# Interleaving norm, value-transpose and early branch work into the matmul streams of the prompt/decode trunk, with a separate staging buffer for one key weight

A Trainium2 kernel in Tile, reviewed for correctness before it was run.

## The reference

~~~python
import jax, jax.numpy as jnp
from jax import lax
import numpy as np
D_MODEL = 1024
BATCH = 1
SEQ = 1024
DEPTH = 2
DEC_BATCH = 1
DEC_SEQ = 32
PAST_LEN = 512
CHUNK = 64
N_A_LAYERS = DEPTH // 2
N_B_LAYERS = DEPTH - N_A_LAYERS
D_RNN = 1408
N_RG_BLOCKS = 16
RG_BLOCK = D_RNN // N_RG_BLOCKS
CONV_W = 4
LRU_C = 8.0
N_HEADS = 16
N_KV_HEADS = 4
HEAD_DIM = 64
GROUP = N_HEADS // N_KV_HEADS
WINDOW = 128
WINDOW_CHUNKS = WINDOW // CHUNK
ROPE_THETA = 10000.0
EPS = 1e-6
kernel_name = "yoco_rglru_swa_sink_stream_step"
def rmsnorm(x, g):
    xf = x.astype(jnp.float32)
    y = xf * lax.rsqrt(jnp.mean(xf * xf, axis=-1, keepdims=True) + EPS)
    return (y * g.astype(jnp.float32)).astype(x.dtype)
def rope(x, pos):
    half = HEAD_DIM // 2
    inv = ROPE_THETA ** (-jnp.arange(half, dtype=jnp.float32) / half)
    ang = pos.astype(jnp.float32)[:, None] * inv[None, :]
    cos = jnp.cos(ang)[None, :, None, :]
    sin = jnp.sin(ang)[None, :, None, :]
    xf = x.astype(jnp.float32)
    x1, x2 = xf[..., :half], xf[..., half:]
    return jnp.concatenate([x1 * cos - x2 * sin, x2 * cos + x1 * sin], axis=-1).astype(x.dtype)
def rglru_block(x, norm_pre, w_in, conv_w, conv_b, w_r, b_r, w_i, b_i, lam, w_out, norm_post,
                conv_buf, h0):
    B, T, _ = x.shape
    u = rmsnorm(x, norm_pre) @ w_in
    branch, gate = u[..., :D_RNN], u[..., D_RNN:]
    ext = jnp.concatenate([conv_buf.astype(branch.dtype), branch], axis=1)
    conv = conv_b + ext[:, 0:T] * conv_w[0]
    for tap in range(1, CONV_W):
        conv = conv + ext[:, tap:tap + T] * conv_w[tap]
    new_conv = ext[:, -(CONV_W - 1):]
    xb = conv.reshape(B, T, N_RG_BLOCKS, RG_BLOCK)
    r = jax.nn.sigmoid(jnp.einsum('btnc,ncd->btnd', xb, w_r).reshape(B, T, D_RNN) + b_r)
    i = jax.nn.sigmoid(jnp.einsum('btnc,ncd->btnd', xb, w_i).reshape(B, T, D_RNN) + b_i)
    log_a = (-LRU_C * r.astype(jnp.float32)) * jax.nn.softplus(-lam.astype(jnp.float32))
    a = jnp.exp(log_a)
    b = jnp.sqrt(-jnp.expm1(2.0 * log_a)) * (i * conv).astype(jnp.float32)
    b = b.at[:, 0].add(a[:, 0] * h0.astype(jnp.float32))
    def combine(lhs, rhs):
        return (lhs[0] * rhs[0], rhs[0] * lhs[1] + rhs[1])
    _, h = lax.associative_scan(combine, (a, b), axis=1)
    new_h = h[:, -1].astype(x.dtype)
    y = (h.astype(x.dtype) * jax.nn.silu(gate)) @ w_out
    return x + rmsnorm(y, norm_post), new_conv, new_h
def shared_kv(h, norm_kv, w_kv, pos):
    B, T, _ = h.shape
    kv = rmsnorm(h, norm_kv) @ w_kv
    kvw = N_KV_HEADS * HEAD_DIM
    k = rope(kv[..., :kvw].reshape(B, T, N_KV_HEADS, HEAD_DIM), pos)
    v = kv[..., kvw:].reshape(B, T, N_KV_HEADS, HEAD_DIM)
    return k, v
def sink_softmax(s, sink):
    m = jnp.maximum(jnp.max(s, axis=-1, keepdims=True), sink)
    p = jnp.exp(s - m)
    return p / (jnp.sum(p, axis=-1, keepdims=True) + jnp.exp(sink - m))
def attend_prompt(q, k, v, sinks):
    B, S = q.shape[:2]
    NC = S // CHUNK
    qb = q.reshape(B, NC, CHUNK, N_KV_HEADS, GROUP, HEAD_DIM)
    def band(t):
        tp = jnp.pad(t, ((0, 0), (WINDOW, 0), (0, 0), (0, 0)))
        tc = tp.reshape(B, NC + WINDOW_CHUNKS, CHUNK, N_KV_HEADS, HEAD_DIM)
        return jnp.concatenate([tc[:, j:j + NC] for j in range(WINDOW_CHUNKS + 1)], axis=2)
    kb, vb = band(k), band(v)
    scale = HEAD_DIM ** -0.5
    s = jnp.einsum('bnqkgd,bnskd->bnkgqs', qb, kb).astype(jnp.float32) * scale
    key_chunk = (jnp.arange(NC)[:, None]
                 + jnp.repeat(jnp.arange(WINDOW_CHUNKS + 1), CHUNK)[None, :] - WINDOW_CHUNKS)
    valid = key_chunk >= 0
    s = jnp.where(valid[None, :, None, None, None, :], s, -jnp.inf)
    sink = sinks.astype(jnp.float32).reshape(N_KV_HEADS, GROUP)[None, None, :, :, None, None]
    p = sink_softmax(s, sink)
    o = jnp.einsum('bnkgqs,bnskd->bnqkgd', p.astype(vb.dtype), vb)
    return o.reshape(B, S, N_HEADS * HEAD_DIM)
def attend_cached(q, k_all, v_all, sinks):
    B, T = q.shape[:2]
    qg = q.reshape(B, T, N_KV_HEADS, GROUP, HEAD_DIM)
    scale = HEAD_DIM ** -0.5
    s = jnp.einsum('btkgd,bskd->bkgts', qg, k_all).astype(jnp.float32) * scale
    sink = sinks.astype(jnp.float32).reshape(N_KV_HEADS, GROUP)[None, :, :, None, None]
    p = sink_softmax(s, sink)
    o = jnp.einsum('bkgts,bskd->btkgd', p.astype(v_all.dtype), v_all)
    return o.reshape(B, T, N_HEADS * HEAD_DIM)
def swa_block(x, pos, norm_pre, w_in, sinks, w_out, norm_post, k, v, attend):
    B, T, _ = x.shape
    qw = N_HEADS * HEAD_DIM
    u = rmsnorm(x, norm_pre) @ w_in
    q = rope(u[..., :qw].reshape(B, T, N_HEADS, HEAD_DIM), pos)
    o = attend(q, k, v, sinks)
    y = (o * jax.nn.silu(u[..., qw:])) @ w_out
    return x + rmsnorm(y, norm_post)
def run_trunk(x, pos, conv_state, rnn_state, attend, a_w, kv_w, b_w):
    new_conv, new_rnn = [], []
    k = v = None
    for layer in range(DEPTH):
        if layer < N_A_LAYERS:
            x, c, h = rglru_block(x, *[w[layer] for w in a_w], conv_state[layer], rnn_state[layer])
            new_conv.append(c)
            new_rnn.append(h)
        else:
            if layer == N_A_LAYERS:
                k, v = shared_kv(x, kv_w[0], kv_w[1], pos)
            j = layer - N_A_LAYERS
            x = swa_block(x, pos, *[w[j] for w in b_w], k, v, attend)
    return x, jnp.stack(new_conv), jnp.stack(new_rnn), k, v
def setup_inputs(seed: int = 0) -> dict:
    key = jax.random.key(seed)
    ks = jax.random.split(key, 32)
    f32 = jnp.float32
    nrm = lambda k, shape, s: jax.random.normal(k, shape, f32) * s
    u = jax.random.uniform(ks[20], (N_A_LAYERS, D_RNN), f32, 0.9, 0.999)
    a0 = u ** (1.0 / LRU_C)
    lru_lambda = jnp.log(a0) - jnp.log1p(-a0)
    return {
        "x_prompt": nrm(ks[0], (BATCH, SEQ, D_MODEL), 1.0),
        "x_sample": nrm(ks[1], (DEC_BATCH, DEC_SEQ, D_MODEL), 1.0),
        "state_conv": nrm(ks[2], (N_A_LAYERS, DEC_BATCH, CONV_W - 1, D_RNN), 1.0),
        "state_rnn": nrm(ks[3], (N_A_LAYERS, DEC_BATCH, D_RNN), 0.5),
        "cache_k": nrm(ks[4], (DEC_BATCH, WINDOW, N_KV_HEADS, HEAD_DIM), 1.0),
        "cache_v": nrm(ks[5], (DEC_BATCH, WINDOW, N_KV_HEADS, HEAD_DIM), 1.0),
        "norm_pre_a": 1.0 + nrm(ks[6], (N_A_LAYERS, D_MODEL), 0.02),
        "w_in_a": nrm(ks[7], (N_A_LAYERS, D_MODEL, 2 * D_RNN), D_MODEL ** -0.5),
        "conv_w_a": nrm(ks[8], (N_A_LAYERS, CONV_W, D_RNN), CONV_W ** -0.5),
        "conv_b_a": nrm(ks[9], (N_A_LAYERS, D_RNN), 0.01),
        "w_gate_r": nrm(ks[10], (N_A_LAYERS, N_RG_BLOCKS, RG_BLOCK, RG_BLOCK), RG_BLOCK ** -0.5),
        "b_gate_r": nrm(ks[11], (N_A_LAYERS, D_RNN), 0.01),
        "w_gate_i": nrm(ks[12], (N_A_LAYERS, N_RG_BLOCKS, RG_BLOCK, RG_BLOCK), RG_BLOCK ** -0.5),
        "b_gate_i": nrm(ks[13], (N_A_LAYERS, D_RNN), 0.01),
        "lru_lambda": lru_lambda,
        "w_out_a": nrm(ks[14], (N_A_LAYERS, D_RNN, D_MODEL), D_RNN ** -0.5),
        "norm_post_a": 1.0 + nrm(ks[15], (N_A_LAYERS, D_MODEL), 0.02),
        "norm_kv": 1.0 + nrm(ks[16], (D_MODEL,), 0.02),
        "w_kv": nrm(ks[17], (D_MODEL, 2 * N_KV_HEADS * HEAD_DIM), D_MODEL ** -0.5),
        "norm_pre_b": 1.0 + nrm(ks[18], (N_B_LAYERS, D_MODEL), 0.02),
        "w_in_b": nrm(ks[19], (N_B_LAYERS, D_MODEL, 2 * N_HEADS * HEAD_DIM), D_MODEL ** -0.5),
        "attn_sinks": nrm(ks[21], (N_B_LAYERS, N_HEADS), 0.5),
        "w_out_b": nrm(ks[22], (N_B_LAYERS, N_HEADS * HEAD_DIM, D_MODEL), (N_HEADS * HEAD_DIM) ** -0.5),
        "norm_post_b": 1.0 + nrm(ks[23], (N_B_LAYERS, D_MODEL), 0.02),
    }
def reference(x_prompt, x_sample, state_conv, state_rnn, cache_k, cache_v,
              norm_pre_a, w_in_a, conv_w_a, conv_b_a, w_gate_r, b_gate_r, w_gate_i, b_gate_i,
              lru_lambda, w_out_a, norm_post_a, norm_kv, w_kv,
              norm_pre_b, w_in_b, attn_sinks, w_out_b, norm_post_b):
    a_w = (norm_pre_a, w_in_a, conv_w_a, conv_b_a, w_gate_r, b_gate_r, w_gate_i, b_gate_i,
           lru_lambda, w_out_a, norm_post_a)
    kv_w = (norm_kv, w_kv)
    b_w = (norm_pre_b, w_in_b, attn_sinks, w_out_b, norm_post_b)
    bp, sp = x_prompt.shape[0], x_prompt.shape[1]
    zero_conv = jnp.zeros((N_A_LAYERS, bp, CONV_W - 1, D_RNN), x_prompt.dtype)
    zero_rnn = jnp.zeros((N_A_LAYERS, bp, D_RNN), x_prompt.dtype)
    pos_p = jnp.arange(sp)
    y_prompt, p_conv, p_rnn, p_k, p_v = run_trunk(
        x_prompt, pos_p, zero_conv, zero_rnn, attend_prompt, a_w, kv_w, b_w)
    pos_s = PAST_LEN + jnp.arange(x_sample.shape[1])
    def attend_sample(q, k, v, sinks):
        k_all = jnp.concatenate([cache_k.astype(k.dtype), k], axis=1)
        v_all = jnp.concatenate([cache_v.astype(v.dtype), v], axis=1)
        return attend_cached(q, k_all, v_all, sinks)
    y_sample, s_conv, s_rnn, s_k, s_v = run_trunk(
        x_sample, pos_s, state_conv, state_rnn, attend_sample, a_w, kv_w, b_w)
    return (y_prompt, y_sample, p_conv, p_rnn, p_k[:, -WINDOW:], p_v[:, -WINDOW:],
            s_conv, s_rnn, s_k, s_v)
_drawn_inputs = setup_inputs
def setup_inputs(seed=0):
    import zlib
    import numpy as np
    out = dict(_drawn_inputs(seed))
    spreads = {}
    factors = {'b_gate_r': 8.0,
     'b_gate_i': 8.0,
     'norm_post_a': 3.101,
     'norm_kv': 2.819,
     'norm_pre_b': 3.649,
     'attn_sinks': 64.0,
     'norm_post_b': 17.281}
    for name, (base, spread) in spreads.items():
        noise = np.random.default_rng([zlib.crc32(name.encode()), seed]).standard_normal(out[name].shape)
        drawn = base * np.exp(spread * noise) if base else spread * noise
        out[name] = __import__('jax').numpy.asarray(drawn.astype(out[name].dtype))
    for name, factor in factors.items():
        out[name] = (out[name] * factor).astype(out[name].dtype)
    return out
~~~

## The kernel before

This version passed the check below.

Parts that the change does not touch are left out, as marked.

~~~python
from contextlib import ExitStack
import numpy as np
import concourse.bass as bass
import concourse.tile as tile
from concourse import mybir
from concourse.masks import make_identity
F32 = mybir.dt.float32
F32R = mybir.dt.float32r
AF = mybir.ActivationFunctionType
ALU = mybir.AluOpType
AX = mybir.AxisListType
PSUM = bass.MemoryType.PSUM
DRAM = bass.MemoryType.DRAM
P = 128
SEQ, DEC = 1024, 32
TOK = SEQ + DEC
GAP = 3
S0 = SEQ + GAP
W = 1060
EPS = 1e-6
NEG = -1e30
KD = 8
MR = 11
NSA = [(0, 384), (384, 768), (768, W)]
NSB = [(0, 384), (384, 768), (768, TOK)]
OUT = [[(0, 384)], [(384, 768), (SEQ, TOK)], [(768, SEQ)]]
YC = [(0, 384), (384, 800)]
NP_A = 12
BLK = 88
def _neighbours(t):
    left, right = (P * t) % BLK, -(P * (t + 1)) % BLK
    out = []
    if t and left:
        out.append((t - 1, P - left, left))
    if t < MR - 1 and right:
        out.append((t + 1, 0, right))
    return out
PACKED, NATIVE = [], []
for _t in range(MR):
    _n = _neighbours(_t)
    _small = _n if sum(n for _, _, n in _n) <= 64 else [min(_n, key=lambda e: e[2])]
    PACKED.append(_small)
    NATIVE.append(next((s for s, _, _ in _n if s not in [e[0] for e in _small]), None))
def width(parts):
    return sum(c1 - c0 for c0, c1 in parts)
# ... lines 46 to 48 left out
def _trunk(ctx, tc, nc, A):
    V, S, G = nc.vector, nc.scalar, nc.gpsimd
    def pool(name, side="left", bufs=1, **kw):
        return ctx.enter_context(tc.tile_pool(name=name, bufs=bufs, side=side, **kw))
    cst = pool("cst")
    dram = ctx.enter_context(tc.tile_pool(name="dram", bufs=1, space=DRAM))
    psctx = ExitStack()
    psum = psctx.enter_context(tc.tile_pool(name="psum", bufs=8, space=PSUM))
    ring = pool("ring")
    def urgent(offset=300):
        return tc.high_priority(offset=offset)
    def pin(i, on=True):
        return tc.keep_in_program_order(i) if on else i
    def bank(name, tag="mm", bufs=None):
        return psum.tile([P, 512], F32, tag=tag, name=name, bufs=bufs or nbank)
    nbank = 8
    GAIN_ACT = ('qA0', 'qB0', 'kA', 'kB')
    HI_DVE = ('ina13', 'ina14')
    LO_POOL = ('ina3', 'ina4', 'ina5', 'gate0', 'gate1', 'ob0_0', 'ob0_1', 'ob0_2')
    ones = cst.tile([P, P], F32, name="ones")
    V.memset(ones, 1.0 / 1024.0)
    epst = cst.tile([P, 1], F32, name="epst")
    V.memset(epst, EPS)
    wps = bank("warmup")
    for i in range(9):
        nc.tensor.matmul(wps[:, :P], ones, ones, start=True, stop=True)
    warm = cst.tile([P, 1], F32, name="warm")
    S.activation(warm, epst, AF.Tanh)
    gains = cst.tile([P, 5 * KD], F32, name="gains")
    nc.scalar.dma_start(gains, A["gains"])
    pa = cst.tile([P, MR, NP_A], F32, name="pa")
    convst = cst.tile([P, MR, 2, 3], F32, name="convst")
    rnnst = cst.tile([P, MR, 2], F32, name="rnnst")
    hscr = dram.tile([MR, P, W], F32, name="hscr")
    def g_of(which, k):
        return gains[:, which * KD + k:which * KD + k + 1]
    def split(dst_hi, dst_lo, src, lo_eng=None, hi_dve=False, behind=False):
        if hi_dve:
            V.tensor_copy(dst_hi, src)
        else:
            pin(S.activation(dst_hi, src, AF.Copy), behind)
        (lo_eng or V).tensor_tensor(dst_lo, src, dst_hi.bitcast(F32), op=ALU.subtract)
    def split_scaled(dst_hi, dst_lo, src, gain, behind=False):
        pin(S.activation(dst_hi, src, AF.Copy, scale=gain), behind)
        V.scalar_tensor_tensor(dst_lo, src, gain, dst_hi.bitcast(F32), op0=ALU.mult, op1=ALU.subtract)
    def weights(src, kn, name, gain=None):
        out = []
        for k0 in range(0, kn, 4):
            kk = min(4, kn - k0)
            raw = ring.tile([P, 4, P], F32, tag="raw", bufs=4, name=f"raw_{name}_{k0}")
            nc.sync.dma_start(raw[:, :kk, :], src[:, k0:k0 + kk, :])
            if gain is not None and name not in GAIN_ACT:
                with urgent():
                    G.tensor_tensor(raw[:, :kk, :], raw[:, :kk, :],
                                    gains[:, gain * KD + k0:gain * KD + k0 + kk].unsqueeze(2).to_broadcast([P, kk, P]),
                                    op=ALU.mult)
            hi = ring.tile([P, 4, P], F32R, tag="whi", bufs=6, name=f"whi_{name}_{k0}")
            lo = ring.tile([P, 4, P], F32R, tag="wlo", bufs=6, name=f"wlo_{name}_{k0}")
            with urgent():
                if name in GAIN_ACT:
                    for i in range(kk):
                        split_scaled(hi[:, i, :], lo[:, i, :], raw[:, i, :], g_of(gain, k0 + i))
                else:
                    split(hi[:, :kk, :], lo[:, :kk, :], raw[:, :kk, :], G if name in LO_POOL else None, name in HI_DVE)
            out += [(hi[:, i, :], lo[:, i, :]) for i in range(kk)]
        return out
    def mm3(ps, ws, xs, last=True):
        n = len(ws)
        for i, ((wh, wl), (xh, xl)) in enumerate(zip(ws, xs)):
            nc.tensor.matmul(ps, wh, xh, start=i == 0, stop=False)
            nc.tensor.matmul(ps, wh, xl, start=False, stop=False)
            nc.tensor.matmul(ps, wl, xh, start=False, stop=last and i == n - 1)
    def rsqrt_of(dst, sq, tmp_pool, nm, n):
        ps = bank(f"ss_{nm}")
        for i, x in enumerate(sq):
            pin(nc.tensor.matmul(ps[:, :n], ones, x, start=i == 0, stop=i == len(sq) - 1))
        y = tmp_pool(f"y_{nm}")
        t = tmp_pool(f"t_{nm}")
        S.activation(y, ps[:, :n], AF.Abs_reciprocal_sqrt, bias=epst, scale=1.0)
# ... lines 128 to 131 left out
    xpool = xctx.enter_context(tc.tile_pool(name="xpool", bufs=1, side="left"))
    rs = xpool.tile([P, W], F32, name="rs")
    xhi = [xpool.tile([P, W], F32R, name=f"xhi{k}") for k in range(KD)]
    xlo = [xpool.tile([P, W], F32R, name=f"xlo{k}") for k in range(KD)]
    bctx = ExitStack()
    rows = bctx.enter_context(tc.tile_pool(name="rows", bufs=1, side="right"))
    NROW, NS = 24, 3
    def row(name, dt=F32, w=W + 3):
        return rows.tile([P, W + 3], dt, tag="row", bufs=NROW, name=name)[:, :w]
    wts = {}
    def prep_in(m):
        wts[m] = weights(A["w_in_a"][m], KD, f"ina{m}")
    def x_of(c0, c1):
        return [(xhi[k][:, c0:c1], xlo[k][:, c0:c1]) for k in range(KD)]
    conv, chl, ext, gw, pack = {}, {}, {}, {}, {}
    def branch_mm(t, ns=(0, 1, 2)):
        if t not in ext:
            ext[t] = row(f"ext{t}")
            G.memset(ext[t][:, 0:3], 0.0)
        banks = []
        for n in ns:
            c0, c1 = NSA[n]
            ps = bank(f"br{t}_{n}")
            mm3(ps[:, :c1 - c0], wts[t], x_of(c0, c1))
            banks.append((n, ps))
        return banks
    def branch_evac(t, banks):
        for n, ps in banks:
            c0, c1 = NSA[n]
            with urgent():
                V.tensor_tensor(ext[t][:, 3 + c0:3 + c1], ps[:, :c1 - c0], rs[:, c0:c1], op=ALU.mult)
    def branch_conv(t, n=None):
        c0, c1 = (0, W) if n is None else NSA[n]
# ... lines 165 to 173 left out
        c = conv[t][:, c0:c1]
        pin(S.activation(c, e[:, c0:c1], AF.Identity, bias=pa[:, t, 4:5], scale=pa[:, t, 0:1]), n == 0)
        for k in (1, 2, 3):
            V.scalar_tensor_tensor(c, e[:, c0 + k:c1 + k], pa[:, t, k:k + 1], c, op0=ALU.mult, op1=ALU.add)
        if n is not None:
            split(*(x[:, c0:c1] for x in chl[t]), c)
    ident = cst.tile([P, P], F32, name="ident")
    make_identity(nc, ident)
    stat = cst.tile([P, 4, 9], F32, name="stat")
# ... lines 183 to 185 left out
    wraw = [ring.tile([P, 4, P], F32, tag="raw", bufs=4, name=f"raw_ina0_{k0}") for k0 in (0, 4)]
# ... lines 187 to 191 left out
    def w_split(key, raws):
        wts[key] = []
        for i, raw in enumerate(raws):
            hi = ring.tile([P, 4, P], F32R, tag="whi", bufs=6, name=f"whi_{key}_{i}")
            lo = ring.tile([P, 4, P], F32R, tag="wlo", bufs=6, name=f"wlo_{key}_{i}")
            split(hi, lo, raw)
            wts[key] += [(hi[:, j, :], lo[:, j, :]) for j in range(4)]
    nc.scalar.dma_start(pa, A["pa"])
    nc.sync.dma_start(wraw[0], A["w_in_a"][0][:, 0:4, :])
# ... lines 201 to 204 left out
    w_split(0, wraw)
    def x_split(n, behind=False):
        c0, c1 = NSA[n]
        for k in range(KD):
            raw = stages[n, k - k % 2][:, k % 2, :]
            split_scaled(xhi[k][:, c0:c1], xlo[k][:, c0:c1], raw, g_of(0, k), behind and k == 0)
    def x_rows(n):
        out = []
        for t in range(3 * n, 3 * n + 3):
            xr = row(f"xr{t}", w=1024)
            nc.sync.dma_start(xr[:P if t < 8 else DEC], A["xr"][t * P:min(t * P + P, TOK)])
            out.append(xr)
        return out
    diag = row("diag", w=W)
    def x_stat(n, rows_):
        s, y, m, r = (stat[:, i, 3 * n:3 * n + 3] for i in range(4))
        with urgent():
            for t, xr in zip(range(3 * n, 3 * n + 3), rows_):
                k = P if t < 8 else DEC
                pin(S.activation(xr[:k], xr[:k], AF.Square, accum_out=stat[:k, 0, t:t + 1]), t in (0, 3))
            S.activation(y, s, AF.Abs_reciprocal_sqrt, bias=epst, scale=1.0 / 1024.0)
            V.tensor_scalar(m, s, 1.0 / 1024.0, EPS, op0=ALU.mult, op1=ALU.add)
            V.tensor_tensor(m, m, y, op=ALU.mult)
            V.scalar_tensor_tensor(m, m, -0.5, y, op0=ALU.mult, op1=ALU.mult)
            V.scalar_tensor_tensor(r, m, 1.5, y, op0=ALU.add, op1=ALU.mult)
            for i, t in enumerate(range(3 * n, 3 * n + 3)):
                k = P if t < 8 else DEC
                V.tensor_scalar(diag[:k, t * P:t * P + k], ident[:k, :k], stat[:k, 3, t:t + 1], None, op0=ALU.mult)
    def x_norm(n):
        ps = bank(f"rs{n}")
        for i, t in enumerate(range(3 * n, 3 * n + 3)):
            m = P if t < 8 else DEC
            pin(nc.tensor.matmul(ps[:, i * P:i * P + m], ones[:m], diag[:m, t * P:t * P + m], start=True, stop=True))
        with urgent():
            if n < 2:
                S.activation(rs[:, NSA[n][0]:NSA[n][1]], ps[:, :384], AF.Copy, scale=1024.0)
            else:
                S.activation(rs[:, 768:SEQ], ps[:, :256], AF.Copy, scale=1024.0)
                S.activation(rs[:, S0:S0 + DEC], ps[:, 256:256 + DEC], AF.Copy, scale=1024.0)
        for m in range(NS):
            branch_evac(m, open_[n][m])
        for m in range(NS):
            branch_conv(m, n)
    open_ = {0: [], 1: [], 2: []}
    def first_mm(n, m):
        if n == 0 and m:
            prep_in(m)
        open_[n].append(branch_mm(m, (n,)))
    x_split(0)
    for m in range(NS):
        first_mm(0, m)
    for k in range(0, KD, 2):
        stages[1, k] = x_load(1, k)
    xr = [x_rows(0)]
    for k in range(0, KD, 2):
        stages[2, k] = x_load(2, k)
    xr += [x_rows(1), x_rows(2)]
    x_split(1)
    x_stat(0, xr[0])
    x_split(2, True)
    x_stat(1, xr[1])
    for n in (1, 2):
        for m in range(NS):
            first_mm(n, m)
            if m == 2 - n:
                x_norm(n - 1)
        if n == 1:
            x_stat(2, xr[2])
    x_norm(2)
    sp = rows.tile([P, 6, MR], F32, name="sp")
    lam = pa[:, :, 7]
    e1, e2, e3, e4 = (sp[:, i, :] for i in range(4))
    nsp, psp = sp[:, 4, :], sp[:, 5, :]
    hb = rows.tile([P, 2, MR], F32, name="hb")
    S.activation(e1, lam, AF.Relu, scale=-1.0)
# ... lines 280 to 307 left out
    def gates(t):
# ... lines 309 to 311 left out
        for g in range(2):
            r = row(f"g{g}_{t}", w=W)
            ri.append(r)
            ws, src = [w[g]], [t]
            if NATIVE[t] is not None:
                ws.append(w[4 + g])
                src.append(NATIVE[t])
            for n, (c0, c1) in enumerate(NSA):
                ps = bank(f"gt{t}_{g}_{n}")[:, :c1 - c0]
                mm3(ps, ws, [(chl[s][0][:, c0:c1], chl[s][1][:, c0:c1]) for s in src], last=False)
                nc.tensor.matmul(ps, w[2 + g][0][:kp], pk[:kp, c0:c1], start=False, stop=False)
                nc.tensor.matmul(ps, w[2 + g][1][:kp], pk[:kp, c0:c1], start=False, stop=True)
                with urgent():
                    S.activation(r[:, c0:c1], ps, AF.Tanh, bias=hb[:, g, t:t + 1], scale=0.5)
# ... lines 326 to 341 left out
    def recur_2(t):
        a, i, u = half.pop(t)
        pin(S.activation(u, u, AF.Sqrt), t == 8)
        if t < 7:
            S.activation(warm, u[:, 0:1], AF.Tanh)
# ... lines 347 to 354 left out
    SQ_POOL = (7, 8, 9, 10)
# ... lines 356 to 360 left out
    def gate_mm(m):
        gq[m] = []
        for n, (c0, c1) in enumerate(NSA):
            ps = bank(f"gb{m}_{n}")
            mm3(ps[:, :c1 - c0], wts[MR + m], x_of(c0, c1))
            gq[m].append(ps)
        del wts[MR + m]
    GATES_AT = ((), (), (), (0,), (1,), (2,), (3,), (4,), (5,), (6,), (7,), (8, 9, 10))
    for t in range(MR):
        if t >= NS:
            branch_evac(t, branch_mm(t))
        wts.pop(t)
        if t >= NS - 2:
            prep_in(t + 2)
        with urgent():
            if t >= NS:
                branch_conv(t)
            if t >= 1:
                prep_gate(t - 1)
        ri = [gates(i) for i in GATES_AT[t]]
        with urgent():
            if t >= NS:
                split(*chl[t], conv[t], behind=True)
            if t >= 1:
                pack_rows(t - 1)
# ... lines 386 to 396 left out
    units = ctx.enter_context(tc.tile_pool(name="units", bufs=1, side="right", reuse_waits="tile"))
    NU, NV, NN = 44, 18, 3
    def unit(name, dt=F32, w=384):
        return units.tile([P, 416], dt, tag="u", bufs=NU, name=name)[:, :w]
    def norm_tile(name, w):
        return units.tile([P, 416], F32, tag="n", bufs=NN, name=name)[:, :w]
    def part(name, w):
        if w > 288:
            return unit(name, F32R, w)
        return units.tile([P, 288], F32R, tag="v", bufs=NV, name=name)[:, :w]
    yraw, yhl, hs = {}, {}, {}
    LATE = (9, 10)
    def load_h(m):
        for n, (c0, c1) in enumerate(NSA):
            hs[m, n] = unit(f"h{m}_{n}", w=c1 - c0)
            (nc.sync if m else nc.gpsimd).dma_start(hs[m, n], hscr[m][:, c0:c1])
    gut = {}
    def gate_evac(m, ns=(0, 1, 2)):
        for n in ns:
            c0, c1 = NSA[n]
            w = c1 - c0
# ... lines 418 to 442 left out
    def prep_outa(gi, m):
        wts[f"{gi}_{m}"] = weights(A["w_out_a"][m], MR, f"outa{gi}_{m}")
    LAG = 5
    load_h(0)
# ... lines 447 to 461 left out
    tabs = kctx.enter_context(tc.tile_pool(name="tabs", bufs=1, side="left", reuse_waits="tile"))
    cos, sin = tabs.tile([P, TOK], F32, name="cos"), tabs.tile([P, TOK], F32, name="sin")
    r1 = tabs.tile([P, TOK], F32, name="r1")
    nc.scalar.dma_start(cos, A["cos"])
    nc.scalar.dma_start(sin, A["sin"])
    kvp = kctx.enter_context(tc.tile_pool(name="kvp", bufs=1, side="left", reuse_waits="tile"))
    lctx = ExitStack()
    late = lctx.enter_context(tc.tile_pool(name="late", bufs=1, side="left", reuse_waits="tile"))
    NT = 12 + 6 * len(LATE)
    for n in range(3):
        for m in LATE:
            w = NSB[n][1] - NSB[n][0]
            hl = [late.tile([P, 384], F32R, tag="t", bufs=NT, name=f"y{x}{m}_{n}")[:, :w] for x in "hl"]
            split(*hl, yraw.pop((m, n)))
            yhl[m, n] = tuple(hl)
    def tmp(name, w=384):
        return late.tile([P, 384], F32, tag="t", bufs=NT, name=name)[:, :w]
    AHEAD = {(1, 0): 1, (1, 1): 1, (1, 2): 0, (4, 0): 0, (4, 1): 0}
    xn = {}
    x1scr = dram.tile([KD, P, TOK], F32, name="x1scr")
    def load_parts(dst, src, parts):
        o = 0
        for c0, c1 in parts:
            nc.sync.dma_start(dst[:, o:o + c1 - c0], src[:, c0:c1])
            o += c1 - c0
    def post_norm(n, zs, acc, gain):
        if gain == 4:
            src, parts = x1scr, OUT[n]
        else:
            src, parts = A["xT"], [NSB[n]] if n < 2 else [(768, SEQ), (S0, S0 + DEC)]
        w = width(parts)
        rest = [unit(f"res{gain}_{n}_{m}", w=w) for m in range(KD)]
        for m, res in enumerate(rest):
            load_parts(res, src[m], parts)
        yield -1
        r = norm_tile(f"r{gain}_{n}", w)
        rsqrt_of(r, acc, lambda nm: norm_tile(nm, w), f"p{gain}_{n}", w)
        yield -1
        ahead = AHEAD[gain, n]
        def scaled(m):
            if m < KD:
                pin(V.tensor_tensor(zs[m], zs[m], r, op=ALU.mult), gain == 4 or n < 2)
        for m in range(ahead):
            scaled(m)
        for m, res in enumerate(rest):
            scaled(m + ahead)
            V.tensor_tensor(zs[m], zs[m], res, op=ALU.add)
            yield m
    def square_sum(sums, z, key, i, w, up=0):
        q = unit(f"q{key}_{i}", w=w)
        with urgent(up):
            S.activation(q, z, AF.Square)
        if i and i not in TERMS.get(key, ()):
            G.tensor_tensor(sums[0], sums[0], q, op=ALU.add)
        else:
            sums.append(q)
    TERMS = {"p1_2": (7,)}
    def norms_a(n, zs, acc):
# ... lines 520 to 522 left out
        for m in post_norm(n, zs, acc, 1):
            if m >= 0:
                xn[m, n] = (part(f"xh{m}_{n}", w), part(f"xl{m}_{n}", w))
                split(*xn[m, n], zs[m])
                nc.scalar.dma_start(x1scr[m][:, c0:c1], zs[m])
                square_sum(acc1, zs[m], f"x1_{n}", m, w)
            yield
        rsqrt_of(r1[:, c0:c1], acc1, lambda nm: norm_tile(nm, w), f"x1_{n}", w)
        for tab in (cos, sin):
            G.tensor_tensor(tab[:, c0:c1], tab[:, c0:c1], r1[:, c0:c1], op=ALU.mult)
    def pump(steps):
        for i in steps:
            next(na[int(i)], None)
    NORM_AT = ((), ("0", "00", "00", "00", "00", "", "", ""), ("1", "11", "110", "11", "11", "", "", ""))
    NORM_KV = (("1", "2" * 10), ("", ""), ("2", ""))
    korder = [k for k in range(MR) if k not in LATE] + list(LATE)
    REUSE = 2
    orders = [list(range(KD))]
    for n in (1, 2):
        last = orders[-1][:-1 - REUSE:-1]
        orders.append(last + [m for m in orders[-1] if m not in last])
    na = []
    for n, order in enumerate(orders):
        zs, acc = {}, []
        w = NSB[n][1] - NSB[n][0]
        for i, m in enumerate(order):
            if i + 1 < KD and f"{n}_{order[i + 1]}" not in wts:
                prep_outa(n, order[i + 1])
            ws = wts[f"{n}_{m}"]
            if n < 2 and i >= KD - REUSE:
                wts[f"{n + 1}_{m}"] = ws
            ps = bank(f"oa{m}_{n}")[:, :w]
            mm3(ps, [ws[k] for k in korder], [yhl[k, n] for k in korder])
            z = tmp(f"z{m}_{n}") if n < 2 else late.tile([P, 288], F32, tag="z", bufs=KD, name=f"z{m}_{n}")
            with urgent(600):
# ... lines 558 to 560 left out
            if n:
                pump(NORM_AT[n][i])
        na.append(norms_a(n, zs, acc))
        if n < 2:
            pump(str(n))
    kscr = dram.tile([4, P, 1280], F32, name="kscr")
    vscr = dram.tile([10, P, 512], F32, name="vscr")
    qscr = dram.tile([4, 4, P, TOK], F32, name="qscr")
    ogscr = dram.tile([6, P, TOK], F32, name="ogscr")
    def att_tile(name, shape, dt, tag, bufs):
        return att.tile([P] + shape, dt, tag=tag, bufs=bufs, name=name)
    def kv_tile(name, shape, dt, tag, bufs=1):
        return kvp.tile([P] + shape, dt, tag=tag, bufs=bufs, name=name)
    def quad(name):
        return kv_tile(name, [4, 384], F32R, "quad")
    def x1_of(c0, c1):
        n = next(i for i in range(3) if NSB[i][0] <= c0 < NSB[i][1])
        o = NSB[n][0]
        return [(xn[k, n][0][:, c0 - o:c1 - o], xn[k, n][1][:, c0 - o:c1 - o]) for k in range(KD)]
    def mm3_steps(ps, ws, xs, every=6):
        n, c = len(ws), 0
        for i, ((wh, wl), (xh, xl)) in enumerate(zip(ws, xs)):
            for l, r in ((wh, xh), (wh, xl), (wl, xh)):
                nc.tensor.matmul(ps, l, r, start=c == 0, stop=c == 3 * n - 1)
                c += 1
                if c % every == 0 and c < 3 * n:
                    yield
    def rope(n, wA, wB, nm, norm=None):
        c0, c1 = NSB[n]
        w = c1 - c0
        pa_, pb_ = bank(f"rA{nm}")[:, :w], bank(f"rB{nm}")[:, :w]
        yield from mm3_steps(pa_, wA, x1_of(c0, c1))
        yield
        yield from mm3_steps(pb_, wB, x1_of(c0, c1))
        if norm is not None:
            norm()
        t = [unit(f"rp{i}{nm}", w=w) for i in range(4)]
        for i, (p, tab) in enumerate(((pa_, cos), (pb_, sin), (pb_, cos), (pa_, sin))):
            V.tensor_tensor(t[i], p, tab[:, c0:c1], op=ALU.mult)
        G.tensor_tensor(t[0], t[0], t[1], op=ALU.subtract)
# ... lines 601 to 603 left out
    rope_out = {}
    def run(gen):
        for _ in gen:
            pass
    def halves(nm, a, b, w):
        q = quad(f"quad{nm}")
        for i, x in enumerate((a, b)):
            split(q[:, i, :w], q[:, 2 + i, :w], x)
        return q
    def k_block(n, wA, wB, norm):
        nm = f"k{n}"
        c0, c1 = NSB[n]
        run(rope(n, wA, wB, nm, norm))
        a, b = rope_out.pop(nm)
        q = halves(nm, a, b, c1 - c0)
        dst = kscr.rearrange("x p c -> p x c")
        if n < 2:
            nc.sync.dma_start(dst[:, :, c0:c1], q.bitcast(F32))
        else:
            nc.sync.dma_start(dst[:, :, c0:SEQ], q[:, :, :256].bitcast(F32))
            nc.sync.dma_start(dst[:, :, 1152:1184], q[:, :, 256:256 + DEC].bitcast(F32))
            for i, x in enumerate((a, b)):
                nc.sync.dma_start(A["o_k"][i], x[:, 128:256 + DEC])
    def prep_m(key, src, kn, gain):
        wts[key] = weights(src, kn, f"{key}", gain=gain)
    def v_pack(nm, src, m):
        v = kv_tile(f"v{nm}", [4, 2, 64], F32R, "vpk", 2)
# ... lines 631 to 633 left out
    def v_rows(n):
        c0, c1 = NSB[n]
        out = []
        for i in range(2):
            ps = bank(f"vc{n}_{i}")[:, :c1 - c0]
            mm3(ps, wts[f"v{i}"], x1_of(c0, c1))
            u = unit(f"vc{n}_{i}", w=c1 - c0)
            V.tensor_tensor(u, ps, r1[:, c0:c1], op=ALU.mult)
            out.append(u)
        return out
    def v_block(t, rows_):
        m = P if t < 8 else DEC
        c0 = (t - t // 3 * 3) * P
        ps = bank(f"v{t}")[:m, :256]
        for i, u in enumerate(rows_):
            pin(nc.tensor.transpose(ps[:, i * P:(i + 1) * P], u[:, c0:c0 + m], ident))
        v = v_pack(t, ps, m)
        nc.sync.dma_start(vscr[t if t < 8 else 9][:m], v[:m].rearrange("p g x d -> p (g x d)").bitcast(F32))
        if t >= 7:
            f = unit(f"vf{t}")
            S.activation(f[:m, :256], ps, AF.Copy)
            nc.sync.dma_start(A["o_v"][(t - 7) * P:(t - 7) * P + m], f[:m, :256])
    vrows = {}
    def v_blocks(n):
        for t in range(3 * n, 3 * n + 3):
            v_block(t, vrows[n])
    def prep_v():
        wts["v0"], wts["v1"] = [], []
        for i in range(4):
            raw = ring.tile([P, 2, 256], F32, tag="raw", bufs=4, name=f"raw_v{i}")
            nc.sync.dma_start(raw, A["wv"][:, 2 * i:2 * i + 2, :])
            for j in range(2):
                hl = [late.tile([P, 384], F32R, tag="t", bufs=NT, name=f"w{x}_v{i}_{j}")[:, :256] for x in "hl"]
                split_scaled(*hl, raw[:, j, :], g_of(2, 2 * i + j))
                for m in range(2):
                    wts[f"v{m}"].append(tuple(x[:, m * P:m * P + P] for x in hl))
    for i, nm in enumerate(("kA", "kB")):
        prep_m(nm, A["w_k"][i], KD, 2)
    ck = unit("ck")
# ... lines 673 to 688 left out
    smask = kv_tile("smask", [256], F32, "smask")
    V.memset(smask, 0.0)
    V.memset(smask[:, 160:], NEG)
    nsnk = kv_tile("nsnk", [20], F32, "nsnk")
    nc.scalar.dma_start(nsnk, A["snk"])
    V.tensor_scalar(nsnk, nsnk, -1.0, None, op0=ALU.mult)
    prep_v()
    for n in range(3):
        k_block(n, wts["kA"], wts["kB"], lambda: pump(NORM_KV[n][0]))
        if n:
            v_blocks(n - 1)
        vrows[n] = v_rows(n)
        pump(NORM_KV[n][1])
    for nm in ("kA", "kB", "v0", "v1"):
        del wts[nm]
    psctx.close()
    psum = ctx.enter_context(tc.tile_pool(name="psum_b", bufs=3, space=PSUM, reuse_waits="tile"))
    nbank = 3
    lctx.close()
    actx = ExitStack()
    att = actx.enter_context(tc.tile_pool(name="att", bufs=1, side="left", reuse_waits="tile"))
    QU, KU, VU, SG, TT = {}, {}, {}, {}, {}
    def q_block(g, n):
        nm = f"q{g}_{n}"
        c0, c1 = NSB[n]
        w = c1 - c0
        yield from rope(n, wts[f"qA{g}"], wts[f"qB{g}"], nm)
        a, b = rope_out.pop(nm)
        q = halves(nm, a, b, w)
# ... lines 718 to 727 left out
    ON_ACT = (2, 3)
    OG_AT = ((0, 1, 2), (3, 4, 5), ())
    PER, NORM_B = (6, 6, 6, 6), (2, 1, 1, 2, 2, 2, 0, 0)
    KB0 = (0, 256, 640)
    KB1 = (384, 768, 1280)
    def load_kv(g, n):
# ... lines 734 to 736 left out
        for dup in range(2):
            for half in range(2):
                p0 = dup * 64 + half * 32
                pin(nc.sync.dma_start(KU[g, n][p0:p0 + 32, :, :w].bitcast(F32),
                                      kscr.rearrange("(l f) p c -> p l f c", l=2)[32 * g:32 * g + 32, :, half, KB0[n]:KB1[n]]),
                    g == 0 and n > 0)
        t0, t1 = KB0[n] // P, KB1[n] // P
        nc.sync.dma_start(VU[g, n][:, :t1 - t0, :].bitcast(F32),
                            vscr.rearrange("t p c -> p t c")[:, t0:t1, g * 128:g * 128 + 128])
    def gate_block(m, n):
        c0, c1 = NSB[n]
        w = c1 - c0
        ps = bank(f"gB{m}_{n}")[:, :w]
        yield from mm3_steps(ps, wts[f"g{m}"], x1_of(c0, c1))
        t, u = unit(f"sg{m}_{n}", w=w), unit(f"su{m}_{n}", w=w)
        with urgent():
# ... lines 753 to 757 left out
    QS = {}
    def stage_s(g, j):
# ... lines 760 to 772 left out
        pt = att_tile(f"P{nm}", [4, 258], F32, "P", 2)
        S.activation(pt[:, :nh, w:w + 1], nsnk[:, sk].unsqueeze(2), AF.Copy)
        for h0 in range(0, nh, 2):
            sb = bank(f"S{nm}_{h0}", "S", 2)
            for h in range(h0, min(h0 + 2, nh)):
                q = QS[g].rearrange("p h c -> p (h c)") if smp else QU[g, n][:, h, P * j - NSB[n][0]:P * j - NSB[n][0] + P]
                s = sb[:, (h - h0) * 256:(h - h0) * 256 + 256]
                for hl in range(2):
                    pin(nc.tensor.matmul(s, q, KU[g, n][:, hl, ks], start=hl == 0, stop=hl == 1), g == 0 and j == 0)
            for h in range(h0, min(h0 + 2, nh)):
                V.tensor_tensor_reduce(pt[:, h, :w], sb[:, (h - h0) * 256:(h - h0) * 256 + w], msk,
# ... lines 784 to 787 left out
        return dict(P=pt, nh=nh, nk=nk, t0=t0, n=n, nm=nm, smp=smp, w=w, rsum=rsum, rl=rl)
    def stage_n(st, behind=True):
        pt, w, rl = st["P"], st["w"], st["rl"]
        V.reciprocal(rl, st["rsum"])
        for h in range(st["nh"]):
            if h in ON_ACT:
                pin(S.activation(pt[:, h, :w], pt[:, h, :w], AF.Copy, scale=rl[:, h:h + 1]), behind and h == ON_ACT[0])
            else:
                V.tensor_scalar(pt[:, h, :w], pt[:, h, :w], rl[:, h:h + 1], None, op0=ALU.mult)
    def stage_t(st):
        nm, w = st["nm"], st["nh"] * P
        st["p"] = []
        for kt in range(st["nk"]):
            tb = bank(f"T{nm}_{kt}", "T", 2)[:, :w]
            for h in range(st["nh"]):
                nc.tensor.transpose(tb[:, h * P:(h + 1) * P], st["P"][:, h, kt * P:(kt + 1) * P], ident)
            hl = [att_tile(f"p{x}{nm}_{kt}", [512], F32R, "p" + x, 2)[:, :w] for x in "hl"]
            split(*hl, tb)
            st["p"].append(hl)
    def stage_o(g, j, st):
        n, w, nk = st["n"], st["nh"] * P, st["nk"]
        ob = bank(f"O{st['nm']}", "O", 1)[:, :w]
        for kt in range(nk):
            for i, x in enumerate(st["p"][kt]):
                nc.tensor.matmul(ob, VU[g, n][:, st["t0"] + kt, :], x, start=kt + i == 0, stop=kt == nk - 1 and i == 1)
        half = kv_tile(f"oh{st['nm']}", [512], F32, "oh")
        S.activation(half[:64, :w], ob[64:128], AF.Copy)
# ... lines 815 to 822 left out
    def finish_og(g, n):
        for i in range(2):
            t, m = TT[g, n][i], 2 * g + i
            V.scalar_tensor_tensor(t, t, 0.5, SG.pop((m, n)), op0=ALU.mult, op1=ALU.mult)
            if g < 3:
                nc.scalar.dma_start(ogscr[m][:, NSB[n][0]:NSB[n][1]], t)
            else:
                ogl[m, n] = t
        del TT[g, n]
    for nm, mi in (("qA0", 0), ("qB0", 1)):
        prep_m(nm, A["w_in_b"][mi], KD, 3)
    for n in range(3):
        run(q_block(0, n))
        if n == 0:
            v_blocks(2)
    def fillers(g):
        for m in (2 * g, 2 * g + 1):
            prep_m(f"g{m}", A["w_in_b"][8 + m], KD, 3)
        for n in range(3):
            for m in (2 * g, 2 * g + 1):
                yield from gate_block(m, n)
            if g == 3:
                for m in OG_AT[n]:
                    load_og(m, 0)
        for m in (2 * g, 2 * g + 1):
            del wts[f"g{m}"]
        if g < 3:
            for x, nm in enumerate("AB"):
                prep_m(f"q{nm}{g + 1}", A["w_in_b"][2 * (g + 1) + x], KD, 3)
            for n in range(3):
                yield from q_block(g + 1, n)
        else:
            yield from out_b(0)
    oghl, zb, accb = {}, {}, {}
    def load_og(m, n):
        w = width(OUT[n])
        oghl[m, n] = (part(f"ogh{m}_{n}", w), part(f"ogl{m}_{n}", w))
        if m < 6:
            raw = unit(f"ogr{m}_{n}", w=w)
            load_parts(raw, ogscr[m], OUT[n])
            split(*oghl[m, n], raw)
            return
        o = 0
# ... lines 866 to 872 left out
    def out_b(n):
# ... lines 874 to 880 left out
        for m in range(KD):
            prep_outb(n, m + 1)
            ps = bank(f"obm{m}_{n}")[:, :w]
            yield from mm3_steps(ps, wts.pop(f"ob{n}_{m}"), [oghl[k, n] for k in range(KD)])
            z = unit(f"zb{m}_{n}", w=w)
            square_sum(accb[n], ps, f"p4_{n}", m, w)
            S.activation(z, ps, AF.Copy, scale=g_of(4, m))
            zb[n].append(z)
            if m < 6:
                load_og(m, n + 1)
# ... lines 891 to 899 left out
    for g in range(4):
# ... lines 901 to 903 left out
        st = {0: stage_s(g, 0)}
        stage_n(st[0], False)
        for j in range(9):
            if j < 8:
                st[j + 1] = stage_s(g, j + 1)
            stage_t(st[j])
            if j < 8:
                stage_n(st[j + 1])
            for _ in range(per - (g == 3 and j > 6)):
                next(fil, None)
            stage_o(g, j, st.pop(j))
            while todo and j >= (2, 5, 8)[todo[0]] and (2 * g + 1, todo[0]) in SG:
                finish_og(g, todo.pop(0))
        if g == 3:
            break
        run(fil)
        for n in todo:
            finish_og(g, n)
    run(fil)
    for n in todo:
        finish_og(3, n)
    actx.close()
    kctx.close()
    fin = ctx.enter_context(tc.tile_pool(name="fin", bufs=1, side="left", reuse_waits="tile"))
    T_AT = ((), (), (), (0, 1), (2, 3), (4, 5), (6, 7), (14, 15))
    wt = {}
    def fin_tile(name, w, tag, dt=F32, bufs=1):
        return fin.tile([P, w], dt, tag=tag, bufs=bufs, name=name)[:, :w]
    def prep_t(c, k):
        raw = ring.tile([P, 4, P], F32, tag="raw", bufs=4, name=f"raw_t{c}_{k}").rearrange("p a b -> p (a b)")
        nc.sync.dma_start(raw, A["w_out_t"][c, k])
        if c and k < 6:
            wt[c, k] = tuple(ring.tile([P, 4, P], F32R, tag=f"w{x}", bufs=6, name=f"wt{x}{c}_{k}").rearrange("p a b -> p (a b)")
                             for x in ("hi", "lo"))
        else:
            wt[c, k] = tuple(fin_tile(f"wt{x}{c}_{k}", 512, "wt" + x, F32R, 10) for x in "hl")
        split(*wt[c, k], raw)
    def out_t():
        gpost = fin_tile("gpost", 1024, "gpost", bufs=1)
        nc.sync.dma_start(gpost, A["gpost"])
        x1t = fin.tile([P, KD, 256], F32, name="x1t")
        nc.sync.dma_start(x1t, x1scr.rearrange("m p c -> p m c")[:, :, 768:SEQ])
        sm = fin.tile([P, 2, 8], F32, name="smt")
# ... lines 947 to 953 left out
        def residual(t):
            for c in range(2):
                xt[t, c] = bank(f"xt{t}_{c}", "ST"[t], 2)
                for i in range(4):
                    nc.tensor.transpose(xt[t, c][:, i * P:(i + 1) * P], x1t[:, 4 * c + i, t * P:(t + 1) * P], ident)
        for c in range(2):
            for t in range(2):
# ... lines 961 to 982 left out
    for m in out_b(1):
        if m is not None:
            for _ in range(NORM_B[m]):
                next(nb, None)
    run(nb)
    nb = norm_b(1)
    next(nb)
    for _ in out_t():
        next(nb, None)
    run(nb)
def layout(i):
    f = np.float32
# ... lines 995 to 1041 left out
    out["cos"] = np.ascontiguousarray(np.tile(np.cos(ang.astype(np.float64)).astype(f).T, (4, 1)))
    out["sin"] = np.ascontiguousarray(np.tile(np.sin(ang.astype(np.float64)).astype(f).T, (4, 1)))
    return out
_OUTS = {"o_y": (KD, P, 800), "o_yt": (2, P, 1024), "o_conv": (P, MR, 2, 3), "o_rnn": (P, MR, 2), "o_k": (2, P, 160), "o_v": (160, 256)}
def kernel(**inputs):
# ... lines 1047 to 1050 left out
    A = {k: nc.dram_tensor(k, a.shape, mybir.dt.from_np(a.dtype), kind="ExternalInput").ap() for k, a in arrays.items()}
    for k, shape in _OUTS.items():
        A[k] = nc.dram_tensor(k, shape, F32, kind="ExternalOutput").ap()
# ... lines 1054 to 1066 left out
~~~

## The change

The change keeps TensorE busy where it used to wait between phases. Norm work now runs in the middle of a branch accumulation group, part of branch 4 is issued one trip early, and the V transposes are spread between the K and Q projection matmuls instead of running as blocks of three. The post-norm steps are spread more evenly over the output projection and K/V phases. The `kA` weights get their own staging slots so that their load need not wait for the shared ring.

~~~diff
--- before.py
+++ after.py
@@ -94,15 +94,18 @@
     def weights(src, kn, name, gain=None):
         out = []
         for k0 in range(0, kn, 4):
             kk = min(4, kn - k0)
-            raw = ring.tile([P, 4, P], F32, tag="raw", bufs=4, name=f"raw_{name}_{k0}")
+            if name == "kA":
+                raw = late.tile([P, 4, P], F32, tag="raw", bufs=2, name=f"raw_{name}_{k0}")
+            else:
+                raw = ring.tile([P, 4, P], F32, tag="raw", bufs=4, name=f"raw_{name}_{k0}")
             nc.sync.dma_start(raw[:, :kk, :], src[:, k0:k0 + kk, :])
             if gain is not None and name not in GAIN_ACT:
                 with urgent():
-                    G.tensor_tensor(raw[:, :kk, :], raw[:, :kk, :],
-                                    gains[:, gain * KD + k0:gain * KD + k0 + kk].unsqueeze(2).to_broadcast([P, kk, P]),
-                                    op=ALU.mult)
+                    pin(G.tensor_tensor(raw[:, :kk, :], raw[:, :kk, :],
+                                        gains[:, gain * KD + k0:gain * KD + k0 + kk].unsqueeze(2).to_broadcast([P, kk, P]),
+                                        op=ALU.mult), name in ("qA1", "qB1"))
             hi = ring.tile([P, 4, P], F32R, tag="whi", bufs=6, name=f"whi_{name}_{k0}")
             lo = ring.tile([P, 4, P], F32R, tag="wlo", bufs=6, name=f"wlo_{name}_{k0}")
             with urgent():
                 if name in GAIN_ACT:
@@ -111,12 +114,14 @@
                 else:
                     split(hi[:, :kk, :], lo[:, :kk, :], raw[:, :kk, :], G if name in LO_POOL else None, name in HI_DVE)
             out += [(hi[:, i, :], lo[:, i, :]) for i in range(kk)]
         return out
-    def mm3(ps, ws, xs, last=True):
+    def mm3(ps, ws, xs, last=True, mid=None, behind=False):
         n = len(ws)
         for i, ((wh, wl), (xh, xl)) in enumerate(zip(ws, xs)):
-            nc.tensor.matmul(ps, wh, xh, start=i == 0, stop=False)
+            if mid and i == n // 2:
+                mid()
+            pin(nc.tensor.matmul(ps, wh, xh, start=i == 0, stop=False), behind and i == 0 or mid and i == n // 2)
             nc.tensor.matmul(ps, wh, xl, start=False, stop=False)
             nc.tensor.matmul(ps, wl, xh, start=False, stop=last and i == n - 1)
     def rsqrt_of(dst, sq, tmp_pool, nm, n):
         ps = bank(f"ss_{nm}")
@@ -143,17 +148,17 @@
         wts[m] = weights(A["w_in_a"][m], KD, f"ina{m}")
     def x_of(c0, c1):
         return [(xhi[k][:, c0:c1], xlo[k][:, c0:c1]) for k in range(KD)]
     conv, chl, ext, gw, pack = {}, {}, {}, {}, {}
-    def branch_mm(t, ns=(0, 1, 2)):
+    def branch_mm(t, ns=(0, 1, 2), mid=None, behind=False):
         if t not in ext:
             ext[t] = row(f"ext{t}")
             G.memset(ext[t][:, 0:3], 0.0)
         banks = []
         for n in ns:
             c0, c1 = NSA[n]
             ps = bank(f"br{t}_{n}")
-            mm3(ps[:, :c1 - c0], wts[t], x_of(c0, c1))
+            mm3(ps[:, :c1 - c0], wts[t], x_of(c0, c1), mid=mid, behind=behind)
             banks.append((n, ps))
         return banks
     def branch_evac(t, banks):
         for n, ps in banks:
@@ -245,12 +250,12 @@
             branch_evac(m, open_[n][m])
         for m in range(NS):
             branch_conv(m, n)
     open_ = {0: [], 1: [], 2: []}
-    def first_mm(n, m):
+    def first_mm(n, m, mid=None, behind=False):
         if n == 0 and m:
             prep_in(m)
-        open_[n].append(branch_mm(m, (n,)))
+        open_[n].append(branch_mm(m, (n,), mid, behind))
     x_split(0)
     for m in range(NS):
         first_mm(0, m)
     for k in range(0, KD, 2):
@@ -264,11 +269,9 @@
     x_split(2, True)
     x_stat(1, xr[1])
     for n in (1, 2):
         for m in range(NS):
-            first_mm(n, m)
-            if m == 2 - n:
-                x_norm(n - 1)
+            first_mm(n, m, (lambda: x_norm(n - 1)) if m == 2 - n else None, m == 3 - n)
         if n == 1:
             x_stat(2, xr[2])
     x_norm(2)
     sp = rows.tile([P, 6, MR], F32, name="sp")
@@ -367,12 +370,14 @@
         del wts[MR + m]
     GATES_AT = ((), (), (), (0,), (1,), (2,), (3,), (4,), (5,), (6,), (7,), (8, 9, 10))
     for t in range(MR):
         if t >= NS:
-            branch_evac(t, branch_mm(t))
+            branch_evac(t, branch_mm(t, (2,) if t == 4 else (0, 1, 2)))
         wts.pop(t)
         if t >= NS - 2:
             prep_in(t + 2)
+        if t == 3:
+            branch_evac(4, branch_mm(4, (0, 1)))
         with urgent():
             if t >= NS:
                 branch_conv(t)
             if t >= 1:
@@ -532,10 +537,10 @@
             G.tensor_tensor(tab[:, c0:c1], tab[:, c0:c1], r1[:, c0:c1], op=ALU.mult)
     def pump(steps):
         for i in steps:
             next(na[int(i)], None)
-    NORM_AT = ((), ("0", "00", "00", "00", "00", "", "", ""), ("1", "11", "110", "11", "11", "", "", ""))
-    NORM_KV = (("1", "2" * 10), ("", ""), ("2", ""))
+    NORM_AT = ((), ("0", "00", "00", "00", "00", "", "", ""), ("1", "11", "110", "1", "1", "1", "", ""))
+    NORM_KV = (("122", "1" + "2" * 8), ("", ""), ("2", ""))
     korder = [k for k in range(MR) if k not in LATE] + list(LATE)
     REUSE = 2
     orders = [list(range(KD))]
     for n in (1, 2):
@@ -612,9 +617,11 @@
         return q
     def k_block(n, wA, wB, norm):
         nm = f"k{n}"
         c0, c1 = NSB[n]
-        run(rope(n, wA, wB, nm, norm))
+        for step, _ in enumerate(rope(n, wA, wB, nm, norm)):
+            if n and step in (2, 6):
+                v_block(3 * n - 3 + step // 3, vrows[n - 1])
         a, b = rope_out.pop(nm)
         q = halves(nm, a, b, c1 - c0)
         dst = kscr.rearrange("x p c -> p x c")
         if n < 2:
@@ -639,8 +646,10 @@
             mm3(ps, wts[f"v{i}"], x1_of(c0, c1))
             u = unit(f"vc{n}_{i}", w=c1 - c0)
             V.tensor_tensor(u, ps, r1[:, c0:c1], op=ALU.mult)
             out.append(u)
+            if n and i == 0:
+                v_block(3 * n - 1, vrows[n - 1])
         return out
     def v_block(t, rows_):
         m = P if t < 8 else DEC
         c0 = (t - t // 3 * 3) * P
@@ -653,11 +662,8 @@
             f = unit(f"vf{t}")
             S.activation(f[:m, :256], ps, AF.Copy)
             nc.sync.dma_start(A["o_v"][(t - 7) * P:(t - 7) * P + m], f[:m, :256])
     vrows = {}
-    def v_blocks(n):
-        for t in range(3 * n, 3 * n + 3):
-            v_block(t, vrows[n])
     def prep_v():
         wts["v0"], wts["v1"] = [], []
         for i in range(4):
             raw = ring.tile([P, 2, 256], F32, tag="raw", bufs=4, name=f"raw_v{i}")
@@ -694,10 +700,8 @@
     V.tensor_scalar(nsnk, nsnk, -1.0, None, op0=ALU.mult)
     prep_v()
     for n in range(3):
         k_block(n, wts["kA"], wts["kB"], lambda: pump(NORM_KV[n][0]))
-        if n:
-            v_blocks(n - 1)
         vrows[n] = v_rows(n)
         pump(NORM_KV[n][1])
     for nm in ("kA", "kB", "v0", "v1"):
         del wts[nm]
@@ -828,14 +832,15 @@
                 nc.scalar.dma_start(ogscr[m][:, NSB[n][0]:NSB[n][1]], t)
             else:
                 ogl[m, n] = t
         del TT[g, n]
+    V_AT = {(0, 6): 6, (1, 2): 7, (1, 6): 8}
     for nm, mi in (("qA0", 0), ("qB0", 1)):
         prep_m(nm, A["w_in_b"][mi], KD, 3)
     for n in range(3):
-        run(q_block(0, n))
-        if n == 0:
-            v_blocks(2)
+        for step, _ in enumerate(q_block(0, n)):
+            if (n, step) in V_AT:
+                v_block(V_AT[n, step], vrows[2])
     def fillers(g):
         for m in (2 * g, 2 * g + 1):
             prep_m(f"g{m}", A["w_in_b"][8 + m], KD, 3)
         for n in range(3):
~~~

## The check

The check is the build for the chip, then a run in the instruction-level simulator with its race detector on. The run must end, and the outputs must be finite and agree with the reference within bounds. The ways it can end:

A. it passes
B. a data race: two accesses to the same memory (SBUF, PSUM or DRAM) that nothing orders, a PSUM bank conflict among them
C. a semaphore race: a wait that different increments can meet, or an increment or clear that is not ordered with a wait and can change what the wait sees
D. deadlock or hang: instructions wait on each other for ever, whether the build finds the cycle, the simulator stops, or the run times out
E. NaN or inf turns up in an output or on the way
F. wrong values: finite, but they differ from the reference by more than the check allows
G. a read of memory that was never written or still holds another tile's data, or an access out of bounds
H. the build refuses the kernel: no space, an operand or instruction that the hardware rules do not allow, or a check of the builder such as low-precision accumulation
I. the chip stops the program with an error

## The review, before the run

**V tiles through `vscr` (least trusted).** The old code ran `v_blocks(n - 1)`, which called `v_block` for `t = 3n-3, 3n-2, 3n-1`. That helper is gone, so the new call sites must cover the same tiles.

- `mm3_steps` with 8 weight pairs issues 24 matmuls and yields at c = 6, 12 and 18.
- Up to the end of its matmuls `rope` therefore yields 3 + 1 + 3 = 7 times, which gives steps 0 to 6. Both steps in `if n and step in (2, 6)` occur.
- The tile is `3 * n - 3 + step // 3`. Step 2 gives `2 // 3 = 0`, but step 6 gives `6 // 3 = 2`, not 1.
- `v_rows(n)` then calls `v_block(3 * n - 1, ...)`, which is offset 2 again.

For n = 1 the calls are t = 0, 2, 2. For n = 2 they are t = 3, 5, 5. `V_AT` adds 6, 7 and 8. Tiles 1 and 4 are never produced.

The visible writer of prompt V rows is `nc.sync.dma_start(vscr[t if t < 8 else 9][:m], ...)` in `v_block`. Row 8 is left for the cache. So `vscr[1]` and `vscr[4]` stay unwritten.

`load_kv` reads `[:, t0:t1, ...]`. With `KB0 = (0, 256, 640)` and `KB1 = (384, 768, 1280)`, n = 0 reads tiles 0..2 and n = 1 reads tiles 2..5. Both hit a hole. Scratch DRAM that was never written holds NaN in the simulator. Unless the read itself is refused, it goes into `VU` and then into the `stage_o` matmul, and a zero probability would not hide it. No mask applies to V. The repeated tile 2 or 5 only rewrites equal data.

**Accumulation split by `mid`.** `x_norm` writes bank `rs{n}` while `br1_1` or `br0_2` is half summed. Each `bank` is a full [P, 512] fp32 bank. The Trainium skill's page "PSUM — Partial Sum Buffer" says a first matmul clears bits only in its own bank and quadrants, so the open sum survives. At most six of the eight banks are live. The lambda runs inside the same trip, so its `n` is right. Safe.

**Early branch 4.** `prep_in(4)` runs at t = 2, and `wts.pop(4)` comes after the last part, `branch_mm(4, (2,))`. `ext[4]` is created once, so its leading zeros are not rewritten. Together the two calls cover all three ranges. One more row of 24 is live at t = 3, before the recurrence pipeline fills. Probably safe, though part of that code is not shown.

**Norm generators.** Each needs 11 advances.
- Norm 1: 1 + 8 + 1 + 1 = 11.
- Norm 2: 2 + 8 + 1 = 11.
- All `xn[*, 1]` exist, and `r1`, `cos` and `sin` for n = 1 are scaled, before `k_block(1)`. Safe.

**Unit slots (44).** At the first rope evacuation there are 32 `xn` tiles, 8 residuals and 1 sum, 41 in all. Four rope tiles make 45. The last one can wait for the Pool subtract that frees `t[1]`, which depends only on `t[0]` and `t[1]`. That is a stall, not a cycle. `vc0_*` afterwards makes 43.

**Norm slots (3).** `r1_2`, y and t fit, because norm 1's r is last used at its ninth step. Safe.

**`late` tag "t" (24).** `prep_v` takes 16 while one z tile is left. Safe.

**PSUM in the Q phase.** `nbank = 3`: `pa_`, `pb_` and one `v{t}` bank fit at step 6. The pinned transposes follow program order, so no cycle appears.

**SBUF space.** `late` grows by 2 × 2 KiB. The visible pools sum to roughly 211 KB, against the ≈208 KiB (212,992 B) in the Trainium skill's page "SBUF — State Buffer". It is tight and probably fits.

**Pins on `qA1`/`qB1`.** They only force program order on Pool. Safe.

**Races.** The DRAM traffic that remains is ordered by tile dependencies. No writer of a tile was made concurrent with its reader.

The fault is the read of the two missing V tiles. The simulator may report it at the read, or as NaN in `VU` or the O bank.

Chances: A 3%, B 2%, C 1%, D 4%, E 36%, F 5%, G 42%, H 6%, I 1%.

Forecast: G

## The result

The version produced NaN or inf.

~~~text
NonfiniteError: vscr_5227 has 16384 nan elements, 33.33333333333333%
~~~

## The repair

A later version passed the same check. Against the failing version:

~~~diff
--- before.py
+++ after.py
@@ -614,19 +614,19 @@
         q = quad(f"quad{nm}")
         for i, x in enumerate((a, b)):
             split(q[:, i, :w], q[:, 2 + i, :w], x)
         return q
     def k_block(n, wA, wB, norm):
         nm = f"k{n}"
         c0, c1 = NSB[n]
         for step, _ in enumerate(rope(n, wA, wB, nm, norm)):
             if n and step in (2, 6):
-                v_block(3 * n - 3 + step // 3, vrows[n - 1])
+                v_block(3 * n - 3 + step // 4, vrows[n - 1])
         a, b = rope_out.pop(nm)
         q = halves(nm, a, b, c1 - c0)
         dst = kscr.rearrange("x p c -> p x c")
         if n < 2:
             nc.sync.dma_start(dst[:, :, c0:c1], q.bitcast(F32))
         else:
             nc.sync.dma_start(dst[:, :, c0:SEQ], q[:, :, :256].bitcast(F32))
             nc.sync.dma_start(dst[:, :, 1152:1184], q[:, :, 256:256 + DEC].bitcast(F32))
             for i, x in enumerate((a, b)):
~~~

## Why

**The fault.** The helper `v_blocks(n - 1)` wrote tiles `3n-3`, `3n-2` and `3n-1`. The change spreads those three calls out. Two of them now sit in `k_block`:

`if n and step in (2, 6):`
`    v_block(3 * n - 3 + step // 3, vrows[n - 1])`

The third sits in `v_rows`: `v_block(3 * n - 1, vrows[n - 1])`.

**The arithmetic.** `mm3_steps` issues 24 matmuls for 8 weight pairs and yields after 6, 12 and 18 of them. `rope` yields 3 + 1 + 3 times up to the end of its matmuls, which gives steps 0 to 6, and both listed steps occur.

- Step 2 gives an offset of `2 // 3 = 0`.
- Step 6 gives an offset of `6 // 3 = 2`, where 1 is needed.
- `v_rows` gives offset 2 again.

For n = 1 the calls write tiles 0, 2, 2. For n = 2 they write tiles 3, 5, 5. `V_AT` adds 6, 7 and 8. Tiles 1 and 4 of `vscr` are never written. Tiles 2 and 5 are written twice with the same rows.

**How the message comes about.** `load_kv` copies `[:, t0:t1, g * 128:g * 128 + 128]` out of `vscr`.

- For n = 0, `KB0` and `KB1` give tiles 0 to 2. That is 3 × 128 × 128 = 49,152 elements. Tile 1 accounts for 128 × 128 = 16,384 of them, which is 33.33%.
- For n = 1 the load covers tiles 2 to 5, and the missing tile 4 would be 25%.

The message reports 16384 elements and 33.33%, so it fits a load for n = 0. It names `vscr`, the source of the copy. It therefore fits the copy itself, before `VU` reaches the matmul in `stage_o`. The simulator fills unwritten memory with NaN, so the missing tile shows up as NaN elements.

**The repair.** `step // 3` becomes `step // 4`. Now `2 // 4 = 0` and `6 // 4 = 1`, so `k_block` writes tiles `3n-3` and `3n-2`, and `v_rows` writes `3n-1`. Each prompt tile is written once. This cures the fault: the missing data is produced, and nothing is hidden from the check. The repair has no other changed line.

Since that version passed, the rest of the change passes the same check as it stands: the split accumulation, the early branch 4, the norm schedule, the `kA` staging slots and the pins.

**Not settled.** The message does not give the group `g` of the load. It also does not show what would have been reported for tile 4.

## On a chip

Yes: by the code, V tiles 1 and 4 would be whatever the scratch DRAM held. By the reference's window, prompt queries 128–383 and 512–767 attend to those keys, so their rows of the prompt output would be computed from those contents, without any error being certain. No page says what unwritten HBM holds, and no chip run is shown.

## The review in hindsight

The review found the fault. The step that decided it was "Step 2 gives `2 // 3 = 0`, but step 6 gives `6 // 3 = 2`, not 1", followed by listing the tiles actually written against the tiles `load_kv` reads.

It chose the wrong letter: G at 42% against E at 36%. Its own sentence "Scratch DRAM that was never written holds NaN in the simulator" already pointed to E. A float read of such memory shows up as NaN elements, and this was DRAM with no other tile's data in it. The review left the choice open with "The simulator may report it at the read, or as NaN in `VU` or the O bank". Even a report at the read, which is what fits here, was a NaN report.

The places it called safe or probably safe were borne out by the repaired version, which keeps all of them and passes. The pass does not confirm each slot, bank or byte count behind those verdicts.

## What to carry to other kernels

When a loop over consecutive tiles is replaced by calls scattered over generator steps, write out every index the new calls produce and compare the list with the tiles the readers load. Work integer divisions such as `step // 3` with each actual step value, since a duplicate means another tile is missing when there are as many calls as tiles. In this simulator a hole in float scratch DRAM appears as NaN, and the share of NaN elements can help narrow down which load met the hole.
